# A change to a kernel

A Trainium2 kernel in Tile. Each change is traced through the code before it is run; then its result is given, and at the end why.

## The inputs

From the reference program:

~~~python
D_MODEL = 2048
BATCH = 1
SEQ = 256
DEPTH = 2
N_MIXERS = 2
N_HGRN_LAYERS = (DEPTH + N_MIXERS - 1) // N_MIXERS
N_NSA_LAYERS = DEPTH // N_MIXERS
RMS_EPS = 1e-6
HGRN_HEAD_DIM = 128
HGRN_HEADS = D_MODEL // HGRN_HEAD_DIM
HGRN_WIDTH = HGRN_HEADS * HGRN_HEAD_DIM
HGRN_CHUNK = 64
NSA_HEAD_DIM = 128
NSA_HEADS = D_MODEL // NSA_HEAD_DIM
NSA_KV_GROUPS = 4
NSA_HPG = NSA_HEADS // NSA_KV_GROUPS
NSA_WIDTH = NSA_HEADS * NSA_HEAD_DIM
NSA_KV_WIDTH = NSA_KV_GROUPS * NSA_HEAD_DIM
N_BRANCH = 3
CMP_BLOCK = 32
CMP_STRIDE = 16
SEL_BLOCK = 64
N_SELECT = 16
WINDOW = 512
PHI_HIDDEN = 128
Q_BLOCK = 32
NSA_PROJ_SIZES = (NSA_WIDTH,) + (NSA_KV_WIDTH,) * 6 + (NSA_HEADS * N_BRANCH, NSA_WIDTH)
NSA_PROJ = sum(NSA_PROJ_SIZES)
NUM_BUCKETS = 32
MAX_DISTANCE = 128
NEG_INF = -1e30
FORCE_SCORE = 1e9
kernel_name = "hybrid_hgrn2_nsa_interleaved"
_first_inputs = setup_inputs
_narrow_inputs = setup_inputs
~~~

The reference program's inputs, by name, type and shape:

~~~text
x: float32 [1, 256, 2048]
norm_gains: float32 [2, 2048]
final_gain: float32 [2048]
rel_bias: float32 [32, 16]
hgrn_lb: float32 [3, 2048]
hgrn_w_in: float32 [1, 2048, 8192]
hgrn_head_gain: float32 [1, 128]
hgrn_w_out: float32 [1, 2048, 2048]
nsa_w_in: float32 [1, 2048, 7216]
nsa_pe_k: float32 [1, 32, 128]
nsa_pe_v: float32 [1, 32, 128]
nsa_phi_k_w1: float32 [1, 4096, 128]
nsa_phi_k_b1: float32 [1, 128]
nsa_phi_k_w2: float32 [1, 128, 128]
nsa_phi_v_w1: float32 [1, 4096, 128]
nsa_phi_v_b1: float32 [1, 128]
nsa_phi_v_w2: float32 [1, 128, 128]
nsa_w_out: float32 [1, 2048, 2048]
~~~

## The kernel

This version passes the check below. Parts that the changes do not touch are left out, as marked.

~~~python
from contextlib import ExitStack
import concourse.bass as bass
import concourse.tile as tile
from concourse import mybir
from concourse._compat import with_exitstack
from concourse.masks import make_identity
F32 = mybir.dt.float32
F32R = mybir.dt.float32r
I32 = mybir.dt.int32
U32 = mybir.dt.uint32
AF = mybir.ActivationFunctionType
ALU = mybir.AluOpType
AX = mybir.AxisListType
P = 128
D = 2048
S = 256
KT = D // P
NH = 16
HD = 128
G = 4
EPS = 1e-6
NEG = -1e30
PIECE = 1024
RAW_BUFS = 6
SPLIT_BUFS = 4
LOAD_AHEAD = 8
SPLIT_AHEAD = 4
BIAS_BUFS = 2
SILU_SLOT = (2, 1, 2, 0)
CMP_BLOCK = 32
CMP_STRIDE = 16
NCMP = (S - CMP_BLOCK) // CMP_STRIDE + 1
QSCALE = HD ** -0.5
BUCKETS = 32
T5_LO = [0, 1, 2, 3, 4, 5, 6, 7, 8, 9, 10, 11, 12, 13, 14, 15]
T5_LO += [min(n for n in range(16, 129) if n ** 16 >= 16 ** 16 * 8 ** k) for k in range(16)]
C_Q, C_KC, C_VC, C_KS, C_VS, C_KW, C_VW, C_GATE, C_Z = 0, 2048, 2560, 3072, 3584, 4096, 4608, 5120, 5168
@with_exitstack
def kernel_body(ctx: ExitStack, tc: tile.TileContext, x, norm_gains, final_gain, rel_bias,
# ... lines 40 to 45 left out
    const = ctx.enter_context(tc.tile_pool(name="const", bufs=1))
    dram = ctx.enter_context(tc.tile_pool(name="dram", bufs=1, space=bass.MemoryType.DRAM))
    raws = ctx.enter_context(tc.tile_pool(name="raws", bufs=RAW_BUFS))
    splits = ctx.enter_context(tc.tile_pool(name="splits", bufs=SPLIT_BUFS))
    psm = ctx.enter_context(tc.tile_pool(name="psm", bufs=4, space=bass.MemoryType.PSUM))
    psa = ctx.enter_context(tc.tile_pool(name="psa", bufs=4, space=bass.MemoryType.PSUM))
    ypool = ctx.enter_context(tc.tile_pool(name="ypool", bufs=1))
    ctx.enter_context(tc.manual_schedule())
    def main_bank():
        return psm.tile([P, 512], F32, tag="main", name="mainps")
    def aux_bank():
        return psa.tile([P, 512], F32, tag="aux", name="auxps")
    gn = const.tile([32, P], F32, name="gn")
    nc.scalar.dma_start(gn, norm_gains.rearrange("a (h d) -> (a h) d", d=P))
    ident = const.tile([P, P], F32, name="ident")
    make_identity(nc, ident)
    nc.scalar.activation(ident[:, 0:1], ident[:, 0:1], AF.Identity)
    mhalf = const.tile([P, 8], F32, name="mhalf")
    nc.gpsimd.memset(mhalf, -0.5)
    def rstd_of(dst, ssq, n):
        nc.gpsimd.tensor_scalar(dst, ssq, 1.0 / n, EPS, op0=ALU.mult, op1=ALU.add)
        nc.gpsimd.tensor_tensor(dst, dst, mhalf[:, :dst.shape[-1]], op=ALU.pow)
    def bcast_rows(dst, scaled, rstd):
        yield
        tp = aux_bank()
        for tt in range(2):
            nc.tensor.transpose(tp[:, tt * P:(tt + 1) * P], rstd[:, tt:tt + 1].to_broadcast([P, P]), ident)
        yield
        nc.vector.tensor_copy(dst, tp[:, :S])
        nc.vector.tensor_scalar(scaled, tp[:, :S], QSCALE, None, op0=ALU.mult)
# ... lines 76 to 79 left out
    def per_piece(ncols):
        return max(1, PIECE // ncols)
    def add_own(load, fn, done=None):
        plan.append((dict(load=load, fn=fn, done=done, before=None), None, bool(done)))
    def add_chunk(w, c0, ncols, kind, src, done=None, before=None, late=False, extra=None, cuts=None):
        n = max(1, PIECE // ncols)
        if cuts is None:
            cuts = [list(range(k, min(k + n, KT))) for k in range(0, KT, n)]
        ch = dict(w=w, c0=c0, n=ncols, kind=kind, src=src, done=done, before=before, late=late)
        for i, kts in enumerate(cuts):
            plan.append((ch, kts, i == len(cuts) - 1))
            for more in (extra or {}).get(i, ()):
                more()
    def emit_load(i):
        ch, kts, _ = plan[i]
        raw = raws.tile([P, PIECE], F32, tag="raw", name="raw")
        if ch is None or "load" in ch:
            (kts if ch is None else ch["load"])(raw)
            return raw
        n = ch["n"]
        nc.sync.dma_start(raw[:, :len(kts) * n].rearrange("p (k c) -> p k c", c=n),
                          ch["w"][kts[0] * P:(kts[-1] + 1) * P, ch["c0"]:ch["c0"] + n]
                          .rearrange("(k p) c -> p k c", p=P))
        return raw
    def emit_hi(i):
        ch, kts, _ = plan[i]
        raw = loaded.pop(i)
        if ch is None:
            return None
        m = PIECE if kts is None else len(kts) * ch["n"]
        hi = splits.tile([P, PIECE], F32R, tag="hi", name="hi")
        nc.scalar.copy(hi[:, :m], raw[:, :m])
        return raw, hi
    def emit_lo(i):
        ch, kts, _ = plan[i]
        if ch is None:
            return
        m = PIECE if kts is None else len(kts) * ch["n"]
        raw, hi = parts[i]
        lo = splits.tile([P, PIECE], F32R, tag="lo", name="lo")
        nc.vector.tensor_sub(lo[:, :m], raw[:, :m], hi[:, :m].bitcast(F32))
        if kts is None:
            parts[i] = hi, lo
            return
        parts[i] = [t[:, :m].rearrange("p (k c) -> p k c", c=ch["n"]) for t in (hi, lo)]
    def mm3(dst, ah, al, bh, bl, first, last):
        for n, (a, b) in enumerate(((ah, bh), (ah, bl), (al, bh))):
            nc.tensor.matmul(dst, a, b, start=first and n == 0, stop=last and n == 2, skip_group_check=True)
    def emit_products(i, between=None):
        ch, kts, last = plan[i]
# ... lines 130 to 144 left out
        def feature_major(k, hv, lv):
            for f in range(n // P):
                fs = slice(f * P, (f + 1) * P)
                mm3(ch["ps"][f // 2][:, (f % 2) * S:(f % 2 + 1) * S], hv[:, fs], lv[:, fs],
                    ah[:, k, :], al[:, k, :], k == 0 and f % 2 == 0, k == KT - 1)
        def token_major(k, hv, lv, tts):
            for tt in tts:
                ts = slice(tt * P, (tt + 1) * P)
                mm3(ch["ps"][tt], ah[:, k, ts], al[:, k, ts], hv, lv, k == 0 and (tt == 0 or not ch["one"]),
                    k == KT - 1)
# ... lines 155 to 163 left out
        for j, k in enumerate(kts):
# ... lines 165 to 168 left out
            if j == 0 and between:
                between()
    def run(gen, delay=0):
        def late():
            for _ in range(2 * delay):
                yield
            yield from gen
        steps.append(late())
    def advance():
        for g in list(steps):
            try:
                next(g)
            except StopIteration:
                steps.remove(g)
    def drain():
        while steps:
            advance()
    def beyond(i, ahead):
        while ahead > 0 and i < len(plan):
            ahead -= plan[i][0] is not None
            i += 1
        return i
    def prefetch(i, ahead):
        n = len(plan)
        while state["hi"] < beyond(i, ahead):
            parts[state["hi"]] = emit_hi(state["hi"])
            state["hi"] += 1
        while state["lo"] < beyond(i, ahead - 1):
            emit_lo(state["lo"])
            state["lo"] += 1
        while state["load"] < min(n, i + LOAD_AHEAD, state["lo"] + RAW_BUFS):
            loaded[state["load"]] = emit_load(state["load"])
            state["load"] += 1
    def start_piece(i):
        while state["hi"] <= min(i, len(plan) - 1):
            j = state["hi"]
            ch, kts, _ = plan[j]
            if ch and ch["before"]:
                ch["before"](kts)
            prefetch(j, 1)
            while state["lo"] <= j:
                emit_lo(state["lo"])
                state["lo"] += 1
            prefetch(j, 0)
    def flush():
        start_piece(2)
        finished = None
        for i, (ch, kts, last) in enumerate(plan):
            starting = ch is not None and ch["before"]
            if ch is not None:
                if finished:
                    finished()
                    finished = None
                advance()
            if not starting:
                prefetch(i, SPLIT_AHEAD)
            if ch is None:
                continue
            emit_products(i, (lambda: start_piece(i + 3)) if starting else None)
            if last and ch["done"]:
                finished = lambda ch=ch: ch["done"](ch.get("ps"))
            advance()
    x1_dram = dram.tile([S, D], F32, name="x1_dram")
    brev_dram = dram.tile([P, NH, 384], F32, name="brev_dram")
    ctxs = {n: ExitStack() for n in ("xg", "start")}
    xgp = ctxs["xg"].enter_context(tc.tile_pool(name="xgp", bufs=1))
    xh = xgp.tile([P, KT, S], F32R, name="xh")
    xl = xgp.tile([P, KT, S], F32R, name="xl")
    yh = ypool.tile([P, KT, S], F32R, name="yh")
    yl = ypool.tile([P, KT, S], F32R, name="yl")
    rstd0 = const.tile([P, 2], F32, name="rstd0")
    rstd1 = const.tile([P, 2], F32, name="rstd1")
    rbc = const.tile([P, S], F32, name="rbc")
    rbcq = const.tile([P, S], F32, name="rbcq")
    pcol = const.tile([P, 2, P], F32, name="pcol")
    gcol = const.tile([P, 32], F32, name="gcol")
    lb = const.tile([P, NH], F32, name="lb")
    oml = const.tile([P, NH], F32, name="oml")
    masks = const.tile([P, 6, 32], U32, name="masks")
    rowmask = const.tile([P, 1], F32, name="rowmask")
    rb2 = rbc[:, None, :].to_broadcast([P, 2, S])
    rbq2 = rbcq[:, None, :].to_broadcast([P, 2, S])
    pair = lambda ap: ap.rearrange("p (a t) -> p a t", a=2)
    hgain = pcol[:, 0, 48:49]
    sp = ctxs["start"].enter_context(tc.tile_pool(name="start", bufs=1))
    xt = sp.tile([P, 2, D], F32, name="xt")
    ssqp = sp.tile([P, 2, 4], F32, name="ssqp")
    ssq = sp.tile([P, 2], F32, name="ssq")
    junk = sp.tile([P, 512], F32, name="junk")
    def load_x(c):
        cs = slice(c * 256, (c + 1) * 256)
        nc.sync.dma_start(xt[:, :, cs], x_rows[:, cs].rearrange("(t p) c -> p t c", p=P))
    def split_x(kts):
        if kts[0] % 2:
            return
        c = kts[0] // 2
        tp = aux_bank()
        for i in range(2):
            for tt in range(2):
                k = 2 * c + i
                nc.tensor.transpose(tp[:, i * S + tt * P:i * S + (tt + 1) * P], xt[:, tt, k * P:(k + 1) * P], ident)
        for i in range(2):
            k = 2 * c + i
            nc.scalar.activation(xh[:, k, :], tp[:, i * S:(i + 1) * S], AF.Identity, scale=gcol[:, k:k + 1])
        for i in range(2):
            k = 2 * c + i
            nc.vector.scalar_tensor_tensor(xl[:, k, :], tp[:, i * S:(i + 1) * S], gcol[:, k:k + 1],
                                           xh[:, k, :].bitcast(F32), op0=ALU.mult, op1=ALU.subtract)
    def norm_x():
        for _ in range(3):
            yield
        for c in range(4):
            for tt in range(2):
                nc.scalar.activation(junk, xt[:, tt, c * 512:(c + 1) * 512], AF.Square,
                                     accum_out=ssqp[:, tt, c:c + 1])
                yield
                yield
        nc.vector.reduce_sum(ssq, ssqp, axis=AX.X)
        rstd_of(rstd0, ssq, D)
    prow = sp.tile([P, 2, P], F32, name="prow")
    brev = const.tile([NH, 384], F32, name="brev")
    rb = sp.tile([BUCKETS, NH], F32, name="rb")
    def setup():
        si = sp.tile([P, 32], I32, name="si")
        ti = sp.tile([P, 32], I32, name="ti")
        nc.gpsimd.iota(si, pattern=[[0, 32]], base=0, channel_multiplier=1)
        nc.gpsimd.iota(ti, pattern=[[1, 32]], base=0, channel_multiplier=0)
        pidx = sp.tile([P, 1], F32, name="pidx")
        nc.gpsimd.iota(pidx, pattern=[[0, 1]], base=0, channel_multiplier=1, allow_small_or_imprecise_dtypes=True)
        thr = sp.tile([P, 7, 32], F32, name="thr")
        for l in range(7):
            nc.gpsimd.memset(thr[:, l], float(2 ** l // 2))
        bk = sp.tile([BUCKETS, 256], F32, name="bk")
        for b in range(BUCKETS):
            n0, n1 = T5_LO[b], (T5_LO[b + 1] if b + 1 < BUCKETS else 256)
            nc.gpsimd.memset(bk[:, 256 - n1:256 - n0], float(b))
        nc.gpsimd.memset(brev[:, 256:], NEG)
        for _ in range(6):
            yield
        nc.vector.tensor_scalar(si, si, 31, None, op0=ALU.bitwise_and)
        xi = sp.tile([P, 32], I32, name="xi")
        nc.vector.tensor_tensor(xi, si, ti, op=ALU.bitwise_xor)
        nc.vector.tensor_scalar(rowmask, pidx, float(CMP_BLOCK - 1), None, op0=ALU.is_ge)
        oneh = sp.tile([BUCKETS, 256], F32, name="oneh")
        nc.vector.tensor_scalar(oneh, bk, pidx[:BUCKETS], None, op0=ALU.is_equal)
        gt = sp.tile([P, 32], F32, name="gt")
        nc.vector.tensor_tensor(gt, ti, si, op=ALU.is_ge)
        xf = sp.tile([P, 32], F32, name="xf")
        nc.gpsimd.tensor_copy(xf, xi)
        yield
        yield
        cg = sp.tile([P, 7, 32], F32, name="cg")
        nc.vector.tensor_tensor(cg, xf[:, None, :].to_broadcast([P, 7, 32]), thr, op=ALU.is_ge)
        nc.vector.tensor_mul(cg, cg, gt[:, None, :].to_broadcast([P, 7, 32]))
        mf = sp.tile([P, 6, 32], F32, name="mf")
        nc.vector.tensor_sub(mf, cg[:, 0:6], cg[:, 1:7])
        nc.gpsimd.tensor_copy(masks, mf)
        yield
        yield
        yield
        pp = aux_bank()
        for i in range(2):
            nc.tensor.transpose(pp[:, i * P:(i + 1) * P], prow[:, i, :], ident)
        nc.tensor.matmul(pp[:NH, 256:512], rb, oneh, start=True, stop=True)
        yield
        nc.vector.tensor_copy(pcol.rearrange("p a b -> p (a b)"), pp[:, :2 * P])
        nc.vector.tensor_copy(brev[:, :256], pp[:NH, 256:512])
        yield
        lb3 = pcol[:, 0, 0:48].rearrange("p (a h) -> p a h", a=3)
        lbm = sp.tile([P, NH], F32, name="lbm")
        lbe = sp.tile([P, 3, NH], F32, name="lbe")
        nc.vector.tensor_max(lbm, lb3[:, 0], lb3[:, 1])
        nc.vector.tensor_max(lbm, lbm, lb3[:, 2])
        nc.vector.tensor_sub(lbe, lb3, lbm[:, None, :].to_broadcast([P, 3, NH]))
        yield
        nc.scalar.activation(lbe, lbe, AF.Exp)
        lbs = sp.tile([P, NH], F32, name="lbs")
        yield
        nc.vector.tensor_add(lbs, lbe[:, 0], lbe[:, 1])
        nc.vector.tensor_add(lbs, lbs, lbe[:, 2])
        nc.vector.reciprocal(lbs, lbs)
        nc.vector.tensor_mul(lb, lbe[:, 0], lbs)
        nc.vector.tensor_scalar(oml, lb, -1.0, 1.0, op0=ALU.mult, op1=ALU.add)
    def store_bias():
        for i in range(4):
            hs = slice(4 * i, 4 * i + 4)
            nc.gpsimd.dma_start(brev_dram[:, hs].rearrange("p h j -> h p j"),
                                brev[hs, None, :].to_broadcast([4, P, 384]))
            for _ in range(4):
                yield
    HG = {}
    def f_of(s, ps):
        for a in range(2):
            HG["F", a] = HG["pool"].tile([P, 512], F32, tag=f"Fg{a}", name="Fg")
            HG["K", a] = HG["pool"].tile([P, 512], F32, tag=f"Kg{a}", name="Kg")
            nc.vector.tensor_mul(pair(HG["K", a]), pair(ps[a]), rb2)
        yield
        yield
        for a in range(2):
            nc.scalar.activation(HG["F", a], HG["K", a], AF.Sigmoid)
            nc.scalar.activation(HG["K", a], HG["K", a], AF.Sigmoid, scale=-1.0)
            yield
            yield
        for a in range(2):
            Fg, Kg = HG["F", a], HG["K", a]
            for h in range(2):
                hs = slice(h * S, (h + 1) * S)
                c = 4 * s + 2 * a + h
                nc.vector.tensor_scalar(Fg[:, hs], Fg[:, hs], oml[:, c:c + 1], lb[:, c:c + 1],
                                        op0=ALU.mult, op1=ALU.add)
                nc.vector.tensor_scalar(Kg[:, hs], Kg[:, hs], oml[:, c:c + 1], None, op0=ALU.mult)
            yield
            yield
    def q_done(ps):
        for a in range(2):
            QQ = HG["pool"].tile([P, 2, 512], F32, tag=f"QQ{a}", name="QQ")
            nc.vector.tensor_mul(pair(QQ[:, 0]), pair(ps[a]), rbq2)
            HG["Q", a] = QQ
    def v_done(ps):
        vt = HG["pool"].tile([P, 2, 512], F32, tag="vt", name="vt")
        for tt in range(2):
            nc.scalar.activation(vt[:, tt], ps[tt], AF.Copy, scale=rstd0[:, tt:tt + 1])
        HG["v"] = vt
    def z_done(ps):
        sz = HG["pool"].tile([P, 2, 512], F32, tag="sz", name="sz")
        for tt in range(2):
            nc.scalar.activation(sz[:, tt], ps[tt], AF.Silu, scale=rstd0[:, tt:tt + 1])
        HG["z"] = sz
    def scores_of(a):
        Fg, Kg, QQ = HG["F", a], HG["K", a], HG["Q", a]
        ST, S32 = HG["ST", a], HG["S32", a]
        nc.vector.tensor_mul(QQ[:, 1], QQ[:, 0], Fg)
        TT = HG["pool"].tile([P, 512], F32, tag="TT", name="TT")
        T, off = Fg, 0
        yield
        bank = [aux_bank(), aux_bank(), None]
        lev = [b.rearrange("p (l j t) -> p l j t", l=4, j=4) for b in bank[:2]]
        for l, h in enumerate((1, 2, 4, 8, 16, 32, 64, 128)):
            if h <= 16:
                i0, i1 = (0, 2) if l == 0 else (l + 1, l + 2)
                dst = lev[i0 // 4]
                q0 = 0 if l == 0 else 1
                for j in range(4):
                    for b in range(4):
                        cs = slice(j * P + 32 * b, j * P + 32 * b + 32)
                        nc.tensor.matmul(dst[32 * b:32 * b + 32, i0 % 4:(i1 - 1) % 4 + 1, j, :], Kg[:, cs],
                                         QQ[:, q0:2, cs], start=True, stop=True, tile_position=(0, 32 * b))
            elif h == 32:
                for j in range(4):
                    for b in (0, 2):
                        c = j * P + 32 * b
                        nc.tensor.matmul(lev[1][32 * b:32 * b + 32, 2, j, :], Kg[:, c:c + 32],
                                         QQ[:, 1, c + 32:c + 64], start=True, stop=True, tile_position=(0, 32 * b))
            elif h == 64:
                bank[2] = aux_bank()
                for j in range(4):
                    nc.tensor.matmul(bank[2][0:64, j * 64:j * 64 + 64], Kg[:, j * P:j * P + 64],
                                     QQ[:, 1, j * P + 64:j * P + 128], start=True, stop=True)
            else:
                for hh in range(2):
                    nc.tensor.matmul(bank[2][:, 256 + hh * P:256 + (hh + 1) * P], Kg[:, hh * S:hh * S + P],
                                     QQ[:, 1, hh * S + P:(hh + 1) * S], start=True, stop=True)
            yield
            if h < 128:
                n = 512 // (2 * h)
                Tv = T.rearrange("p (n two) -> p n two", two=2)
                Qv = QQ[:, 1].rearrange("p (n two h) -> p n two h", two=2, h=h)
                Kv = Kg.rearrange("p (n two h) -> p n two h", two=2, h=h)
                nc.vector.tensor_mul(Qv[:, :, 1], Qv[:, :, 1], Tv[:, :, 0:1].to_broadcast([P, n, h]))
                nc.vector.tensor_mul(Kv[:, :, 0], Kv[:, :, 0], Tv[:, :, 1:2].to_broadcast([P, n, h]))
                if h < 64:
                    Tn = TT[:, off:off + n]
                    off += n
                    nc.vector.tensor_mul(Tn, Tv[:, :, 0], Tv[:, :, 1])
                    T = Tn
            if h == 8:
                for i in range(4):
                    nc.vector.copy_predicated(S32, masks[:, i, None, :].to_broadcast([P, 4, 32]), lev[0][:, i])
            elif h == 32:
                for i in range(4, 6):
                    nc.vector.copy_predicated(S32, masks[:, i, None, :].to_broadcast([P, 4, 32]), lev[1][:, i - 4])
                for b in (0, 2):
                    rs = slice(32 * b, 32 * b + 32)
                    nc.scalar.copy(ST[rs, :, 0:3:2, 32 * b + 32:32 * b + 64],
                                   lev[1][rs, 2].rearrange("p (h t) c -> p h t c", h=2))
                for b in range(4):
                    rs = slice(32 * b, 32 * b + 32)
                    nc.gpsimd.tensor_copy(ST[rs, :, 0:3:2, rs], S32[rs].rearrange("p (h t) c -> p h t c", h=2))
            elif h == 128:
                nc.scalar.copy(ST[0:64, :, 0:3:2, 64:128],
                               bank[2][0:64, 0:256].rearrange("p (h t c) -> p h t c", h=2, t=2))
                nc.vector.tensor_copy(ST[:, :, 1, :], bank[2][:, 256:512].rearrange("p (h c) -> p h c", h=2))
            yield
    def mix_of(s, a):
        hg = HG["pool"]
        ST, vt, sz = HG["ST", a], HG["v"], HG["z"]
        yield
        o = aux_bank()
        ov = o.rearrange("p (t h d) -> p t h d", t=2, h=2)
        for hh in range(2):
            vs = [vt[:, tt, (2 * a + hh) * P:(2 * a + hh + 1) * P] for tt in range(2)]
            nc.tensor.matmul(ov[:, 0, hh], ST[:, hh, 0], vs[0], start=True, stop=True)
            nc.tensor.matmul(ov[:, 1, hh], ST[:, hh, 1], vs[0], start=True, stop=False)
            nc.tensor.matmul(ov[:, 1, hh], ST[:, hh, 2], vs[1], start=False, stop=True)
        yield
        oss = hg.tile([P, 4], F32, tag="oss", name="oss")
        rs = hg.tile([P, 4], F32, tag="rs", name="rs")
        y = hg.tile([P, 2, 2, P], F32, tag=f"y{a}", name="y")
        for tt in range(2):
            for hh in range(2):
                nc.scalar.activation(y[:, tt, hh], ov[:, tt, hh], AF.Square,
                                     accum_out=oss[:, 2 * tt + hh:2 * tt + hh + 1])
        rstd_of(rs, oss, HD)
        yield
        yield
        for tt in range(2):
            for hh in range(2):
                nc.vector.scalar_tensor_tensor(y[:, tt, hh], ov[:, tt, hh], rs[:, 2 * tt + hh:2 * tt + hh + 1],
                                               sz[:, tt, (2 * a + hh) * P:(2 * a + hh + 1) * P],
                                               op0=ALU.mult, op1=ALU.mult)
        yield
        yield
        yield
        yt = aux_bank()
        for hh in range(2):
            for tt in range(2):
                nc.tensor.transpose(yt[:, hh * S + tt * P:hh * S + (tt + 1) * P], y[:, tt, hh], ident)
        yield
        us = slice(4 * s + 2 * a, 4 * s + 2 * a + 2)
        dh, dl = (t[:, us].rearrange("p h t -> p (h t)") for t in (yh, yl))
        nc.scalar.activation(dh, yt, AF.Identity, scale=hgain)
        yield
        nc.vector.scalar_tensor_tensor(dl, yt, hgain, dh.bitcast(F32), op0=ALU.mult, op1=ALU.subtract)
    def open_hg():
        drain()
        ctxs.pop("start").close()
        ctxs["hg"] = ExitStack()
        HG["pool"] = ctxs["hg"].enter_context(tc.tile_pool(name="hg", bufs=1))
        for a in range(2):
            HG["ST", a] = HG["pool"].tile([P, 2, 3, P], F32, name=f"ST{a}")
            nc.gpsimd.memset(HG["ST", a], 0.0)
            HG["S32", a] = HG["pool"].tile([P, 4, 32], F32, name=f"S32{a}")
            nc.gpsimd.memset(HG["S32", a], 0.0)
    X = (xh, xl)
    for s in range(4):
        def on_f(ps, s=s):
            if s == 0:
                open_hg()
            if s == 0:
                run(bcast_rows(rbc, rbcq, rstd0))
                run(store_bias(), 8)
            run(f_of(s, ps), 1 if s == 0 else 0)
        def on_q(ps):
            q_done(ps)
            run(scores_of(0))
            run(scores_of(1), 7)
        def on_z(ps, s=s):
            z_done(ps)
            run(mix_of(s, 0))
            run(mix_of(s, 1), 1)
        add_chunk(w_in1, 2048 + 512 * s, 512, "t", X, on_f, before=split_x if s == 0 else None,
                  cuts=[[0], [1]] + [[k, k + 1] for k in range(2, KT, 2)] if s == 0 else None)
        add_chunk(w_in1, 512 * s, 512, "t", X, on_q)
        add_chunk(w_in1, 4096 + 512 * s, 512, "n", X, v_done)
        add_chunk(w_in1, 6144 + 512 * s, 512, "n", X, on_z)
    ssq1 = const.tile([P, 2, 4], F32, name="ssq1")
    ssum = const.tile([P, 2], F32, name="ssum")
    tok = lambda ap, c0, n: ap[:, c0:c0 + n].rearrange("(t p) c -> p t c", p=P)
    res = {}
    def residual(name, ap, c0, n):
        return lambda: plan.append((None, residual_load(name, ap, c0, n), False))
    def residual_load(name, ap, c0, n):
        def load(raw):
            res[name] = raw[:, :2 * n].rearrange("p (t c) -> p t c", t=2)
            nc.sync.dma_start(res[name], tok(ap, c0, n))
        return load
    def x1_of(c, ps):
        x1p, xr = ctxs["x1p"], res["x", c]
        x1 = x1p.tile([P, 2, 512], F32, tag="x1", name="x1")
        sq = x1p.tile([P, 512], F32, tag="sq", name="sq")
        for tt in range(2):
            nc.vector.tensor_add(x1[:, tt], ps[tt], xr[:, tt])
        nc.gpsimd.dma_start(tok(x1_dram, 512 * c, 512), x1)
        yield
        tps = []
        for h in range(2):
            tp = aux_bank()
            tps.append(tp)
            for i in range(2):
                for tt in range(2):
                    c0 = (2 * h + i) * P
                    nc.tensor.transpose(tp[:, i * S + tt * P:i * S + (tt + 1) * P], x1[:, tt, c0:c0 + P], ident)
        yield
        ks = [4 * c + i for i in range(4)]
        srcs = [tps[i // 2][:, (i % 2) * S:(i % 2 + 1) * S] for i in range(4)]
        for k, src in zip(ks, srcs):
            nc.scalar.activation(xh[:, k, :], src, AF.Identity, scale=gcol[:, 16 + k:17 + k])
        yield
        for k, src in zip(ks, srcs):
            nc.vector.scalar_tensor_tensor(xl[:, k, :], src, gcol[:, 16 + k:17 + k], xh[:, k, :].bitcast(F32),
                                           op0=ALU.mult, op1=ALU.subtract)
        yield
        for tt in range(2):
            nc.scalar.activation(sq, x1[:, tt], AF.Square, accum_out=ssq1[:, tt, c:c + 1])
        if c == 3:
            yield
            yield
            nc.vector.reduce_sum(ssum, ssq1, axis=AX.X)
            rstd_of(rstd1, ssum, D)
            yield
            yield
            yield from bcast_rows(rbc, rbcq, rstd1)
    def on_x1(c):
        def done(ps):
            if c == 0:
                drain()
                ctxs.pop("hg").close()
                ctxs["x1c"] = ExitStack()
                ctxs["x1p"] = ctxs["x1c"].enter_context(tc.tile_pool(name="x1p", bufs=2))
            run(x1_of(c, ps))
        return done
    for c in range(4):
        add_chunk(w_out1, 512 * c, 512, "n", (yh, yl), on_x1(c),
                  extra={1: [residual(("x", c - 1), x_rows, 512 * (c - 1), 512)]} if c else None)
    NS = {}
    def open_ns():
        drain()
        ctxs.pop("x1p")
        ctxs.pop("x1c").close()
        ctxs["ns"] = ExitStack()
        NS["p2"] = ctxs["ns"].enter_context(tc.tile_pool(name="ns", bufs=2))
        n1 = ctxs["ns"].enter_context(tc.tile_pool(name="ns1", bufs=1))
        for name, shape in (("K", [P, G, 536]), ("Vs", [P, 2, 512]), ("Vw", [P, 2, 512])):
            NS[name] = [n1.tile(shape, F32R, name=name + part) for part in "hl"]
        NS["gate"] = n1.tile([P, 2, NH, 3], F32, name="gate")
        NS["one"] = n1.tile([P, 1], F32, name="one")
        nc.gpsimd.memset(NS["one"], 1.0)
        scratch = NS["p2"].tile([P, 816], F32, tag="L", name="scratch", bufs=1)
        NS["w2k"], NS["w2v"] = scratch[:, 0:P], scratch[:, P:2 * P]
        NS["abs"] = scratch[:66, 256:512]
        NS["hid"], NS["gelu"] = (scratch[:, c0:c0 + 64].rearrange("p (g n) -> p g n", g=G) for c0 in (512, 576))
        NS["bia"] = scratch[:, 640:641]
        nc.gpsimd.memset(NS["hid"][:, :, NCMP:], 0.0)
        for name, shape in (("Vc", [P, 512]), ("pc", [P, 2, 2, P])):
            NS[name] = n1.tile(shape, F32R, name=name)
            nc.gpsimd.memset(NS[name].bitcast(F32), 0.0)
        nc.gpsimd.dma_start(NS["w2k"], phi_k_w2[0])
        nc.gpsimd.dma_start(NS["w2v"], phi_v_w2[0])
    def kc_done(name, *args):
        def done(ps):
            if name == "kc":
                open_ns()
            kz = [NS["p2"].tile([P, 2, S], F32, tag="zs", name="kz") for _ in range(2)]
            for j in range(2):
                nc.vector.tensor_mul(kz[j], pair(ps[j]), rb2)
            run(compress(name, kz, *args))
        return done
    def compress(name, kz, pe0):
        ns = NS["p2"]
        kh = ns.tile([P, 66 * 16], F32R, tag="ot", name="kh")
        kl = ns.tile([P, 66 * 16], F32R, tag="ot", name="kl")
        pe = pcol[:, 1, pe0:pe0 + 32]
        srcs = [(slice(512 * j, 512 * j + 512), kz[j].rearrange("p a t -> p (a t)")) for j in range(2)]
        srcs.append((slice(1024, 1056), pe))
        yield
        for cs, src in srcs:
            nc.scalar.copy(kh[:, cs], src)
        yield
        yield
        for cs, src in srcs:
            nc.vector.tensor_sub(kl[:, cs], src, kh[:, cs].bitcast(F32))
        NS[name] = [t.rearrange("p (m q) -> p m q", q=16) for t in (kh, kl)]
    def compress_products(name, i):
        def products(wh, wl):
            if i == 0:
                NS[name, "ps"] = aux_bank()
            kh, kl = NS[name]
            wh, wl = (t.rearrange("p (a q c) -> p a q c", a=2, q=4) for t in (wh, wl))
            for q in range(4):
                mm3(NS[name, "ps"][:66, :256], kh[:, :, 4 * i + q], kl[:, :, 4 * i + q], wh[:, :, q, :], wl[:, :, q, :],
                    i == 0 and q == 0, i == 3 and q == 3)
        return products
    def phi(name, b1, finish):
        ab = NS[name, "ps"]
        abs_, hid_all, bia = NS["abs"], NS["hid"], NS["bia"]
        hid, t1 = hid_all[:, :, :NCMP], NS["gelu"][:, :, :NCMP]
        nc.scalar.copy(abs_, ab[:66, :256])
        yield
        abt = aux_bank()
        for a in range(2):
            nc.tensor.transpose(abt[:, a * 66:(a + 1) * 66], abs_[:, a * P:(a + 1) * P], ident[:66, :66])
        yield
        nc.vector.tensor_add(bia, b1, abt[:, 64:65])
        nc.vector.tensor_add(bia, bia, abt[:, 66 + 65:66 + 66])
        av = abt[:, 0:64].rearrange("p (g m) -> p g m", g=G)
        bv = abt[:, 66:130].rearrange("p (g m) -> p g m", g=G)
        nc.vector.tensor_scalar(hid, av[:, :, :NCMP], bia, None, op0=ALU.add)
        nc.vector.tensor_add(hid, hid, bv[:, :, 1:])
        nc.vector.tensor_mul(t1, hid, hid)
        nc.vector.tensor_scalar(t1, t1, 0.044715, 1.0, op0=ALU.mult, op1=ALU.add)
        nc.vector.tensor_mul(t1, t1, hid)
        yield
        yield
        nc.scalar.activation(t1, t1, AF.Sigmoid, scale=1.5957691216057308)
        yield
        yield
        nc.vector.tensor_mul(hid, hid, t1)
        yield
        cp = aux_bank()
        finish(cp, hid_all)
    def split_of(src, hi, lo, col=None):
        for s_, h in zip(src, hi):
            if col is None:
                nc.scalar.copy(h, s_)
            else:
                nc.scalar.activation(h, s_, AF.Copy, scale=col[0])
                col = col[1:] + col[:1]
        yield
        yield
        for s_, h, l in zip(src, hi, lo):
            if col is None:
                nc.vector.tensor_sub(l, s_, h.bitcast(F32))
            else:
                nc.vector.scalar_tensor_tensor(l, s_, col[0], h.bitcast(F32), op0=ALU.mult, op1=ALU.subtract)
                col = col[1:] + col[:1]
    def finish_k(cp, hid):
        n = NCMP + 1
        nc.tensor.matmul(cp[:, :G * n], NS["w2k"], hid.rearrange("p g n -> p (g n)"), start=True, stop=True)
        cp = cp[:, :G * n].rearrange("p (g n) -> p g n", g=G)
        run(split_of([cp, cp[:, :, 0:8]], *([t[:, :, 264:280], t[:, :, 0:8]] for t in NS["K"])))
    def finish_v(cp, hid):
        for g in range(G):
            nc.tensor.matmul(cp[:NCMP, g * P:(g + 1) * P], hid[:, g, :NCMP], NS["w2v"], start=True, stop=True)
        v, cp = NS["Vc"], cp[:NCMP]
        nc.scalar.copy(v[0:NCMP], cp)
        nc.scalar.copy(v[32:32 + NCMP], cp)
        nc.vector.tensor_sub(v[64:64 + NCMP], cp, v[0:NCMP].bitcast(F32))
    def k_done(off):
        def done(ps):
            ks = [NS["p2"].tile([P, 2, S], F32, tag="zs", name="ks") for _ in range(2)]
            for j in range(2):
                nc.vector.tensor_mul(ks[j], pair(ps[j]), rb2)
            run(split_of(ks, *([t[:, 2 * j:2 * j + 2, off:off + 256] for j in range(2)] for t in NS["K"])))
        return done
    def vs_done(ps):
        run(split_of(ps, *([t[:, tt] for tt in range(2)] for t in NS["Vs"]),
                     [rstd1[:, tt:tt + 1] for tt in range(2)]))
    def vw_done(j):
        n = 280 if j == 0 else 232
        def done(ps):
            gate = NS["gate"]
            run(split_of([p[:, :n] for p in ps], *([t[:, tt, 280 * j:280 * j + n] for tt in range(2)] for t in NS["Vw"]),
                         [rstd1[:, tt:tt + 1] for tt in range(2)]))
            if j == 1:
                for tt in range(2):
                    nc.scalar.activation(gate[:, tt].rearrange("p h c -> p (h c)"), ps[tt][:, 232:280], AF.Sigmoid,
                                         scale=rstd1[:, tt:tt + 1])
                NS["bias"] = {}
                for a in range(2):
                    get_bias(0, a)
                nc.vector.tensor_scalar(gate[:, 0, :, 0], gate[:, 0, :, 0], rowmask, None, op0=ALU.mult)
        return done
    def q_done1(g):
        def done(ps):
            qs = [NS["p2"].tile([P, 2, S], F32, tag="zs", name="qs") for _ in range(2)]
            for a in range(2):
                nc.vector.tensor_mul(qs[a], pair(ps[a]), rbq2)
                run(q_split(g, a, qs[a]), 1 + 2 * a)
            if g == 0:
                for n in range(G):
                    run(attend(n), 12 * n + 2)
        return done
    def q_split(g, a, q):
        NS["q", g, a] = [NS["p2"].tile([P, 2, S], F32R, tag="q" + part, name="q" + part, bufs=3) for part in "hl"]
        yield from split_of([q], *([t] for t in NS["q", g, a]))
    def get_bias(g, a):
        b = NS["p2"].tile([P, 2, S], F32, tag="bias", name="bias", bufs=BIAS_BUFS)
        src = brev_dram[:, 4 * g + 2 * a:4 * g + 2 * a + 2, :]
        nc.gpsimd.dma_start(b, bass.AP(tensor=src.tensor, offset=src.offset + HD - 1,
                                       ap=[[NH * 384 - 1, P], [384, 2], [1, S]]))
        NS["bias"][a] = b
    def attend(g):
# ... lines 751 to 754 left out
        def logits(h):
            b0, b1, b2 = aux_bank(), aux_bank(), aux_bank()
            ks = [t[:, g] for t in NS["K"]]
            first = [bass.AP(tensor=k.tensor, offset=k.offset, ap=[list(k.ap[0]), [280, 2], [1, 136]]) for k in ks]
            for tt, dst, (kh, kl) in ((0, b0[:, 0:272], first), (1, b1[:, 0:272], [k[:, 8:280] for k in ks]),
                                      (1, b2[:, 0:256], [k[:, 280:536] for k in ks])):
                qh, ql = (t[:, h % 2, tt * P:(tt + 1) * P] for t in NS["q", g, h // 2])
                mm3(dst, qh, ql, kh, kl, True, True)
            l = ns.tile([P, 816], F32, tag="L", name="L", bufs=1)
            mx = ns.tile([P, 6], F32, tag="mx", name="mx")
            sm = ns.tile([P, 6], F32, tag="sm", name="sm")
# ... lines 766 to 774 left out
        def biased(h):
            l, sm, prt, mx = L[h]
            for i, lg, b, dst in prt:
                nc.vector.tensor_tensor_reduce(out=dst, in0=lg, in1=b, op0=ALU.add, op1=ALU.max, scale=1.0,
                                               scalar=-3e38, accum_out=mx[:, i:i + 1])
            nc.vector.tensor_scalar(mx, mx, -1.0, None, op0=ALU.mult)
        def exps(h):
            l, sm, prt, mx = L[h]
            for i, lg, b, dst in prt:
                nc.scalar.activation(dst, dst, AF.Exp, bias=mx[:, i:i + 1], accum_out=sm[:, i:i + 1])
        def weigh(h):
            l, sm, prt, _ = L[h]
            sm3 = sm.rearrange("p (t c) -> p t c", t=2)
            nc.vector.reciprocal(sm, sm)
            nc.vector.tensor_mul(sm3, sm3, gate[:, :, 4 * g + h, :])
            for i, lg, b, dst in prt:
                if i in (4, 5):
                    nc.scalar.activation(dst, dst, AF.Copy, scale=sm[:, i:i + 1])
                else:
                    nc.vector.tensor_scalar(dst, dst, sm[:, i:i + 1], None, op0=ALU.mult)
        def transposes(h):
            l, _, _, _ = L.pop(h)
            a, hh = h // 2, h % 2
            if hh == 0:
                pT[a] = [ns.tile([P, 6, 2, P], F32R, tag="p" + part, name="p" + part, bufs=1) for part in "hl"]
            t1, t2 = aux_bank(), aux_bank()
            for i, c0 in enumerate((0, 128, 304, 432)):
                nc.tensor.transpose(t1[:, i * P:(i + 1) * P], l[:, c0:c0 + P], ident)
            for i, c0 in enumerate((560, 688)):
                nc.tensor.transpose(t2[:, i * P:(i + 1) * P], l[:, c0:c0 + P], ident)
            nc.tensor.transpose(t2[:47, 256:384], l[:, 256:303], ident)
            L["t", h] = t1, t2
        def evacuate(h):
            t1, t2 = L.pop(("t", h))
            a, hh = h // 2, h % 2
            ph, pl = pT[a]
            srcs = ((t1.rearrange("p (a t) -> p a t", a=4), slice(0, 4)),
                    (t2[:, 0:256].rearrange("p (a t) -> p a t", a=2), slice(4, 6)))
            pc = NS["pc"][:, hh]
            for t, ks in srcs:
                nc.scalar.copy(ph[:, ks, hh, :], t)
            for tt in range(2):
                nc.scalar.copy(pc[64:64 + NCMP, tt], t2[32 * tt:32 * tt + NCMP, 256:384])
            for t, ks in srcs:
                nc.vector.tensor_sub(pl[:, ks, hh, :], t, ph[:, ks, hh, :].bitcast(F32))
            nc.vector.tensor_copy(pc[0:NCMP], pc[64:64 + NCMP].bitcast(F32))
            for tt in range(2):
                nc.vector.tensor_sub(pc[32:32 + NCMP, tt], t2[32 * tt:32 * tt + NCMP, 256:384],
                                     pc[64:64 + NCMP, tt].bitcast(F32))
        def values(a, half):
            if half == 0:
                pT["o"] = aux_bank()
                if a == 0:
                    ot = ns.tile([P, 66 * 16], F32, tag="ot", name="ot")
# ... lines 829 to 834 left out
            for n, (v, st, i) in enumerate(blocks):
                mm3(dst, *(t[:, st, gs] for t in v), *(t[:, i].rearrange("p h t -> p (h t)") for t in pT[a]),
                    half == 0 and n == 0, False)
            nc.tensor.matmul(dst, Vc[:79, gs], NS["pc"][:79, :, half], start=False, stop=True, skip_group_check=True)
        def values_out(a):
            o = pT["o"]
            nc.scalar.copy(pT["ot"][:, 2 * a:2 * a + 2], o.rearrange("p (t h c) -> p h t c", t=2, h=2))
        turns = {}
        def at(slot, after, f, *a):
            turns.setdefault(2 * slot + after, []).append((f, a))
        for h in range(4):
            at(3 * h, 1, logits, h)
# ... lines 847 to 862 left out
    def z_done1(g):
        def done(ps):
            run(gated(g, ps, NS.pop(("o", g))))
        return done
    def gated(g, ps, ov):
        ks = [slice(4 * g + 2 * a, 4 * g + 2 * a + 2) for a in range(2)]
        zs = [NS["p2"].tile([P, 2, S], F32, tag="zs", name="zs") for _ in range(2)]
# ... lines 870 to 890 left out
    def w1_piece(name, w1, i, b1, finish):
        wv = w1[0].rearrange("(a q d) c -> d a q c", a=2, d=P)
        def load(raw):
            rv = raw.rearrange("p (a q c) -> p a q c", a=2, q=4)
            for a in range(2):
                nc.sync.dma_start(rv[:, a], wv[:, a, 4 * i:4 * i + 4])
        def done(_):
            run(phi(name, b1, finish))
        return lambda: add_own(load, compress_products(name, i), done if i == 3 else None)
    kw1 = lambda i: w1_piece("kc", phi_k_w1, i, pcol[:, 0, 49:50], finish_k)
# ... lines 901 to 915 left out
    FN = {}
    def open_fin():
        drain()
        ctxs.pop("ns").close()
        ctxs.pop("xg").close()
        ctxs["fin"] = ExitStack()
        fin = ctxs["fin"].enter_context(tc.tile_pool(name="fin", bufs=1))
        for name, shape in (("x2", [P, 2, D]), ("fg", [P, D]), ("ssq", [P, 2, 4]), ("ss", [P, 2]), ("ms", [P, 2, 3]),
                            ("sq", [P, 512])):
            FN[name] = fin.tile(shape, F32, name="fin_" + name)
        nc.gpsimd.dma_start(FN["fg"], bass.AP(tensor=final_gain.tensor, offset=final_gain.offset,
                                              ap=[[0, P], [1, D]]))
    def x2_of(c, c0, n, ps):
        x2 = FN["x2"][:, :, c0:c0 + n]
        for tt in range(2):
            nc.vector.tensor_add(x2[:, tt], ps[tt], res["x1", c][:, tt])
        yield
        for tt in range(2):
            nc.scalar.activation(FN["sq"][:, :n], x2[:, tt], AF.Square, accum_out=FN["ssq"][:, tt, c:c + 1])
        yield
        for tt in range(2):
            nc.vector.tensor_mul(x2[:, tt], x2[:, tt], FN["fg"][:, c0:c0 + n])
        if c == 3:
            mean_so_far()
    def x2_done(c, c0, n):
        def done(ps):
            if c == 0:
                open_fin()
            run(x2_of(c, c0, n, ps))
        return done
    def finish(tt, ps):
# ... lines 947 to 959 left out
    def mean_so_far():
        for tt in range(2):
            nc.vector.reduce_sum(FN["ss"][:, tt:tt + 1], FN["ssq"][:, tt], axis=AX.X)
            nc.vector.tensor_scalar(FN["ms"][:, tt, 0:1], FN["ss"][:, tt:tt + 1], 1.0 / D, EPS, op0=ALU.mult, op1=ALU.add)
# ... lines 964 to 982 left out
    state["load"] = RAW_BUFS
    gp = aux_bank()
    nc.tensor.transpose(gp[:, :32], gn, ident[:32, :32])
    nc.vector.tensor_copy(gcol, gp[:, :32])
    start_piece(0)
    for i in range(10):
        nc.tensor.transpose(gp[:, 256:256 + P], ident, ident)
    run(setup())
    run(norm_x())
    flush()
    drain()
    ctxs.pop("fin").close()
_INS = ['x', 'norm_gains', 'final_gain', 'rel_bias', 'hgrn_lb', 'hgrn_w_in', 'hgrn_head_gain', 'hgrn_w_out',
        'nsa_w_in', 'nsa_pe_k', 'nsa_pe_v', 'nsa_phi_k_w1', 'nsa_phi_k_b1', 'nsa_phi_k_w2',
        'nsa_phi_v_w1', 'nsa_phi_v_b1', 'nsa_phi_v_w2', 'nsa_w_out']
_OUTS = [((1, 256, 2048), 'float32')]
def kernel(**inputs):
# ... lines 1000 to 1006 left out
    for name in _INS:
        a = _np.ascontiguousarray(inputs[name])
        arrays[f"in_{name}_dram"] = a
        args.append(nc.dram_tensor(f"in_{name}_dram", a.shape, _mybir.dt.from_np(a.dtype), kind="ExternalInput").ap())
    for i, (shape, dtype) in enumerate(_OUTS):
        dt = _mybir.dt.from_np(_np.dtype(dtype))
        args.append(nc.dram_tensor(f"out_{i}_dram", shape, dt, kind="ExternalOutput").ap())
# ... lines 1014 to 1019 left out
~~~

## The check

Each version is built for the chip and then run in the instruction-level simulator with its race detector on. The run must end, and the outputs must be finite and agree with the reference within bounds. A version can fail by a data race, a semaphore race, a deadlock, NaN or inf, wrong values, a read of memory that it has not written, or a refusal by the build. The simulator fills memory that was never written with NaN and refuses most reads of bytes that still belong to an earlier tile. Tile gives a tile its slot at its first write; tiles of one tag take their slots in the order in which the code first writes them, while other ready work may be reordered; a deadlock over slots is found when the kernel is built. The race detector takes semaphore waits and drains, with what follows from them, as order. Queue order serves between TensorE's matmuls and transposes, except in the row-tile case below; on another engine it does not order a compute instruction's write after an earlier compute instruction's read, whatever the distance. It also counts as data races, when nothing orders them, two engines on one PSUM bank and 32-partition quadrant, reads included; two matmuls from different row tiles of one tiling mode into one bank and quadrant; and two Pool instructions in which different Q7 cores both read or both write the same 16 partitions, the cores being counted from each operand's start partition. A wait on an engine's compute instruction covers its earlier compute instructions. Most reads of SBUF or PSUM bytes last written under another tensor's name are refused, padding included.

## Change 1, to the kernel above

~~~diff
--- before.py
+++ after.py
@@ -401,11 +401,12 @@
         TT = HG["pool"].tile([P, 512], F32, tag="TT", name="TT")
         T, off = Fg, 0
         yield
-        bank = [aux_bank(), aux_bank(), None]
-        lev = [b.rearrange("p (l j t) -> p l j t", l=4, j=4) for b in bank[:2]]
+        lev = []
         for l, h in enumerate((1, 2, 4, 8, 16, 32, 64, 128)):
             if h <= 16:
                 i0, i1 = (0, 2) if l == 0 else (l + 1, l + 2)
+                if h in (1, 8):
+                    lev.append(aux_bank().rearrange("p (l j t) -> p l j t", l=4, j=4))
                 dst = lev[i0 // 4]
                 q0 = 0 if l == 0 else 1
                 for j in range(4):
@@ -420,13 +421,13 @@
                         nc.tensor.matmul(lev[1][32 * b:32 * b + 32, 2, j, :], Kg[:, c:c + 32],
                                          QQ[:, 1, c + 32:c + 64], start=True, stop=True, tile_position=(0, 32 * b))
             elif h == 64:
-                bank[2] = aux_bank()
+                far = aux_bank()
                 for j in range(4):
-                    nc.tensor.matmul(bank[2][0:64, j * 64:j * 64 + 64], Kg[:, j * P:j * P + 64],
+                    nc.tensor.matmul(far[0:64, j * 64:j * 64 + 64], Kg[:, j * P:j * P + 64],
                                      QQ[:, 1, j * P + 64:j * P + 128], start=True, stop=True)
             else:
                 for hh in range(2):
-                    nc.tensor.matmul(bank[2][:, 256 + hh * P:256 + (hh + 1) * P], Kg[:, hh * S:hh * S + P],
+                    nc.tensor.matmul(far[:, 256 + hh * P:256 + (hh + 1) * P], Kg[:, hh * S:hh * S + P],
                                      QQ[:, 1, hh * S + P:(hh + 1) * S], start=True, stop=True)
             yield
             if h < 128:
@@ -441,7 +442,7 @@
                     off += n
                     nc.vector.tensor_mul(Tn, Tv[:, :, 0], Tv[:, :, 1])
                     T = Tn
-            if h == 8:
+            if h == 4:
                 for i in range(4):
                     nc.vector.copy_predicated(S32, masks[:, i, None, :].to_broadcast([P, 4, 32]), lev[0][:, i])
             elif h == 32:
@@ -456,8 +457,8 @@
                     nc.gpsimd.tensor_copy(ST[rs, :, 0:3:2, rs], S32[rs].rearrange("p (h t) c -> p h t c", h=2))
             elif h == 128:
                 nc.scalar.copy(ST[0:64, :, 0:3:2, 64:128],
-                               bank[2][0:64, 0:256].rearrange("p (h t c) -> p h t c", h=2, t=2))
-                nc.vector.tensor_copy(ST[:, :, 1, :], bank[2][:, 256:512].rearrange("p (h c) -> p h c", h=2))
+                               far[0:64, 0:256].rearrange("p (h t c) -> p h t c", h=2, t=2))
+                nc.vector.tensor_copy(ST[:, :, 1, :], far[:, 256:512].rearrange("p (h c) -> p h c", h=2))
             yield
     def mix_of(s, a):
         hg = HG["pool"]
@@ -521,7 +522,7 @@
         def on_q(ps):
             q_done(ps)
             run(scores_of(0))
-            run(scores_of(1), 7)
+            run(scores_of(1))
         def on_z(ps, s=s):
             z_done(ps)
             run(mix_of(s, 0))
~~~

### Trace

1. The diff in its order.
   - Hunk 1: the list `bank` goes. `lev` starts empty, and a tag "aux" bank is appended when `h in (1, 8)`.
   - Hunk 2: `bank[2]` becomes the local `far`, used by the h=64 and h=128 matmuls.
   - Hunk 3: the masked copies of `lev[0][:, 0..3]` into `S32` move from h == 8 to h == 4.
   - Hunk 4: the two readers at h == 128 now name `far`.
   - Hunk 5: `run(scores_of(1), 7)` becomes `run(scores_of(1))`. This shifts every access of the second generator, including tag "TT" in pool "hg" with bufs=1.

2. Indices of hunk 1. At h=1, l=0, the pair is (0, 2), so `dst = lev[0]` takes slots 0 and 1. At h=2, l=1, the pair is (2, 3), slot 2 of `lev[0]`. At h=4, l=2, the pair is (3, 4), slot 3 of `lev[0]`. At h=8, l=3, the pair is (4, 5) and `i0 // 4` is 1; the second append happens just before, so `lev[1]` exists and slot 0 is written. At h=16, slot 1. At h=32 the branch writes `lev[1][..., 2, j, :]`. Every index finds its bank; no out-of-range access.

3. Does the moved copy read slots not yet written? After the h=4 matmuls, `lev[0]` holds slots 0 to 3. The h=8 matmuls write only `lev[1]`. The copies read `lev[0][:, i]` for i = 0..3, all four column tiles of 32 partitions each, so all 128 partitions of 512 columns are written. Nothing of level 8 was needed there, and `masks` 4 and 5 remain with the h == 32 copies. Closed: each read follows its own writers through tile dependencies.

4. Is `far` bound wherever used? It is assigned at h=64, and the later uses are in the h=64 and h=128 trips of one generator frame, whose locals survive `yield`. Columns 0:256 on partitions 0:64 are written at h=64, and 256:512 on all 128 at h=128. The copies read `far[0:64, 0:256]` and `far[:, 256:512]`, which match. The ACT copy and the DVE copy touch the same bank as before, and Tile orders same-bank accesses. Closed.

5. Segments of `scores_of`, a segment being what runs in one `advance()`. Segment 0 does the `QQ[:, 1]` multiply and calls tile() for TT. For level index l, the matmuls are in segment 2l+1 and the DVE work in segment 2l+2. So h=1 is 1 and 2, h=4 is 5 and 6, h=8 is 7 and 8, h=32 is 11 and 12, h=64 is 13 and 14, h=128 is 15 and 16.

6. Aux banks with both generators in step; the pool has 4. Per generator, `lev[0]` lives from segment 1 to 6, `lev[1]` from 7 to 12, `far` from 13 to 16. One live bank each, two in all. A `mix_of` of the previous group started 16 advances before `on_q` (the eight pieces of the F chunk, two advances each), and its last work, with its delay of 1, falls around the same point; at most a bank or so is added. Question: could a bank be demanded whose readers come later? Two plus that stays within 4. Closed.

7. Per-unit buffers in step. `Fg`, `Kg`, `QQ` carry tags `Fg{a}`, `Kg{a}`, `QQ{a}`; `ST` and `S32` are also separate by `a`. These do not collide between a=0 and a=1. The remaining one is `TT = HG["pool"].tile([P, 512], F32, tag="TT", name="TT")`, with no `a` in the tag, in `tc.tile_pool(name="hg", bufs=1)`. There is exactly one slot.

8. Accesses of TT in one generator, by hand. `T` starts as `Fg`.
   - h=1 (segment 2): n = 256, `Tn = TT[:, 0:256]` is written from `Fg`; this is the first write.
   - h=2 (segment 4): n = 128, reads `TT[:, 0:256]` through `Tv`, writes 256:384.
   - h=4 (segment 6): n = 64, writes 384:448.
   - h=8: writes 448:480; h=16: 480:496.
   - h=32 (segment 12): n = 8, reads 480:496, writes 496:504.
   - h=64 (segment 14): n = 4, reads `Tv` of 496:504 for the Q and K multiplies; `h < 64` is false, so no write. This is the last access.

9. Timing before the change. With delay 7, `late()` yields 14 times, so the second generator's segment 2 falls at step 16, after the first generator's last TT read at step 14. The one slot was free in code order. This settles why the constant 7 worked.

10. Timing after. `advance()` walks `steps` in order, both generators appended together. At step 2 the first generator writes its TT, then the second writes its own TT in the same step. The second tile needs the slot at that first write. The first TT still has accesses at steps 4, 6, 8, 10, 12 and 14, emitted later under `manual_schedule()`.

11. Can another order rescue this? The slot is released only after all accessors of TT(0), the last being the DVE multiplies at step 14. Those sit behind the `Tn` multiply of unit 1 at step 2 on the same DVE queue, which the manual schedule holds in code order. The Trainium skill on the Vector engine describes ACT/DVE queues as strict FIFO, so a DVE instruction that waits holds those behind it. The write waits for the release, and the release waits for instructions after the write. The cycle closes in group s=0 already, on the first `on_q`.

12. Is it a stale or foreign read instead? That would need TT(1) to be granted the bytes while TT(0) is live. With one slot and a release depending on every accessor, the grant is not made; the cycle is found when slots are assigned at build. The left-out parts of `emit_products` do not alter the tag or its single buffer.

13. Weighing. The level indices, the moved masked copies, `far`, and the aux bank count all close. The lost delay of 7 makes two overlapping live tiles of tag "TT" in one buffer, and this is certain on the schedule as written. The forecast is a slot deadlock, reported at the build, ahead of any run.

Verdict before the run: it deadlocks (chance of passing: 3 in 100).

### Result

The version deadlocked.

~~~text
DeadlockException: Deadlock detected!
Tile raw_991 (needed by I-992, InstDMACopy from kernel.py::100) is waiting for a slot of tag 'raw' (without tag= or offset=, a tile's tag is its name) of pool 'raws' (bufs=6); all of that tag's slots are held by raw_741, raw_775, raw_805, raw_835, raw_874, raw_934.
Tile TT_869 (needed by I-929, InstTensorTensor from kernel.py::443) is waiting for a slot of tag 'TT' (without tag= or offset=, a tile's tag is its name) of pool 'hg' (bufs=1); all of that tag's slots are held by TT_867.
Tile hi_1110 (needed by I-1111, InstTensorCopy from kernel.py::111) is waiting for a slot of tag 'hi' (without tag= or offset=, a tile's tag is its name) of pool 'splits' (bufs=4); all of that tag's slots are held by hi_1051, hi_870, hi_930, hi_987.
If the tiles on a line above must be live at the same time, raise bufs= for their tag or give some of them another tag.
  line 1015, in kernel: with _tile.TileContext(nc) as tc:
~~~

## Trying a fix

Steps 7 to 11 found it: TT_869, first written by I-929 at kernel.py::443, waits for the only "TT" slot of pool "hg", held by TT_867. The raw_991 and hi_1110 waits likely stand behind it. Each unit needs its own slot; a tag per `a` keeps both generators in step.

~~~diff
--- before.py
+++ after.py
@@ -399,5 +399,5 @@
         ST, S32 = HG["ST", a], HG["S32", a]
         nc.vector.tensor_mul(QQ[:, 1], QQ[:, 0], Fg)
-        TT = HG["pool"].tile([P, 512], F32, tag="TT", name="TT")
+        TT = HG["pool"].tile([P, 512], F32, tag=f"TT{a}", name="TT")
         T, off = Fg, 0
         yield
~~~

With tags "TT0" and "TT1" neither first write needs the other unit's slot, and the next group's write follows all readers of its own tag. The new slot costs 2 KiB per partition; the printed pools come to roughly 170 KiB beside about 208 KiB usable. Aux banks stay at two in step, with `lev[0]`, `lev[1]` and `far` released in turn, so four suffice. A hidden fault in left-out lines is the remaining, small risk. Chance of passing: 91 in 100.

The patched version passed the check.

The run confirms that one slot per unit ends the cycle, with both generators still in step; it proves no hunk alone, and the patched version was not run on a chip. The patch cures the fault and gives up 2 KiB per partition, no overlap. The forecast's "roughly 170 KiB" holds only while "hg" is open: the later pool "ns" is larger. No other printed tag needs the same mend.

## Why change 1 failed

The rule is the stated slot behaviour: a tile takes its slot at its first write, and a slot held by a live tile is released only after that tile's last access. That those accesses keep their code order on VectorE under `manual_schedule()` is likely: it fits the message, which alone does not prove it. In the passing kernel the delay of 7 protected these lines, since it put unit 1's first TT write after unit 0's last read.

On a chip. The build stops while the instructions are being ordered, so no program exists and nothing reaches a chip.

The trace in hindsight. The forecast was right, by the true cause: steps 7, 8 and 10 find the shared tag, its lifetime and the overlap.

Step 6 is false in "started 16 advances before `on_q`". The F and Q chunks both lie between, 16 pieces and 32 advances. `mix_of` with delay 1 ends at its step 11, so "falls around the same point" is false too; the bank conclusion survives more easily.

Step 11 names the wrong page: the words strict FIFO for ScalarE and VectorE stand on the Trainium skill's TensorE and PSUM pages, while its DVE operand page speaks of one in-order queue. The argument is unchanged.

Step 12 touched left-out `emit_products` without needing it. The message settles step 12's doubt: the slot was not granted. The patched version keeps the `lev` and `far` changes and passes, which supports steps 2 to 4 and the bank conclusion of step 6.

To carry over. When a change removes or shortens the delay between two generators that share a tag with one buffer, list each one's first write and last access in advance steps. If the second's first write comes before the first's last access on one engine whose code order `manual_schedule()` holds, the slot can never be released.
